# A change to a kernel

A Trainium2 kernel in raw Bass. Each change is traced through the code before it is run; then its result is given, and at the end why.

## The inputs

From the reference program:

~~~python
D_MODEL = 1024
BATCH = 1
SEQ = 256
DEPTH = 2
DEC_BATCH = 8
DEC_SEQ = 1
PAST_LEN = 2048
PAGE_SIZE = 128
HEAD_SIZE = 64
N_HEADS = D_MODEL // HEAD_SIZE
DECAY_LORA = 64
AAA_LORA = 64
GATE_LORA = 128
CONV_WIDTH = 31
D_FF = ((8 * D_MODEL // 3 + 127) // 128) * 128
N_EXPERTS = 8
TOP_K = 2
D_FF_EXPERT = D_FF // 2
N_RWKV = (DEPTH + 1) // 2
N_CONV = DEPTH // 2
RMS_EPS = 1e-6
LN_EPS = 1e-5
GN_EPS = 64e-5
kernel_name = "rwkv7_conformer_conv_hybrid_adaln_step"
~~~

The reference program's inputs, by name, type and shape:

~~~text
x_prompt: float32 [1, 256, 1024]
x_sample: float32 [8, 1, 1024]
state_wkv: float32 [1, 8, 16, 64, 64]
state_shift: float32 [1, 8, 1024]
state_conv: float32 [1, 8, 30, 1024]
c_prompt: float32 [1, 1024]
c_sample: float32 [8, 1024]
ada_w: float32 [2, 1024, 6144]
ada_b: float32 [2, 6144]
norm_mix_g: float32 [2, 1024]
norm_ffn_g: float32 [2, 1024]
rw_mu: float32 [1, 6, 1024]
rw_wr: float32 [1, 1024, 1024]
rw_wk: float32 [1, 1024, 1024]
rw_wv: float32 [1, 1024, 1024]
rw_wo: float32 [1, 1024, 1024]
rw_w0: float32 [1, 1024]
rw_w1: float32 [1, 1024, 64]
rw_w2: float32 [1, 64, 1024]
rw_a0: float32 [1, 1024]
rw_a1: float32 [1, 1024, 64]
rw_a2: float32 [1, 64, 1024]
rw_g1: float32 [1, 1024, 128]
rw_g2: float32 [1, 128, 1024]
rw_kk: float32 [1, 1024]
rw_ka: float32 [1, 1024]
rw_rk: float32 [1, 16, 64]
rw_lnx_g: float32 [1, 1024]
rw_lnx_b: float32 [1, 1024]
cv_pw1_w: float32 [1, 1024, 2048]
cv_pw1_b: float32 [1, 2048]
cv_dw_w: float32 [1, 31, 1024]
cv_dw_b: float32 [1, 1024]
cv_ln_g: float32 [1, 1024]
cv_ln_b: float32 [1, 1024]
cv_pw2_w: float32 [1, 1024, 1024]
cv_pw2_b: float32 [1, 1024]
ffn_w1: float32 [1, 1024, 2816]
ffn_w3: float32 [1, 1024, 2816]
ffn_w2: float32 [1, 2816, 1024]
moe_router_w: float32 [1, 1024, 8]
moe_router_b: float32 [1, 8]
moe_w1: float32 [1, 8, 1024, 1408]
moe_w3: float32 [1, 8, 1024, 1408]
moe_w2: float32 [1, 8, 1408, 1024]
final_g: float32 [1024]
final_ada_w: float32 [1024, 2048]
final_ada_b: float32 [2048]
~~~

## The kernel

This version passes the check below. Parts that the changes do not touch are left out, as marked.

~~~python
from contextlib import ExitStack
import concourse.bass as bass
from concourse import mybir
F32 = mybir.dt.float32
I32 = mybir.dt.int32
ALU = mybir.AluOpType
ACT = mybir.ActivationFunctionType
AX = mybir.AxisListType.X
D = 1024
NB = D // 128
SEQ = 256
NS = 8
T = SEQ + NS
NC = 1 + NS
# ... lines 15 to 21 stand in the diff
FE = 11
CAP = 96
NJ = NE + (2 * T) // CAP
# ... lines 25 to 50 left out
def build(nc, io):
    ctx = ExitStack()
    with ctx:
        arena = ctx.enter_context(nc.sbuf_tensor("arena", [128, 53100], F32))
        top = [0]
        def at(off, *shape):
            n = 1
            for s in shape:
                n *= s
            v = arena[:, off:off + n]
            if len(shape) == 2:
                v = v.rearrange("p (a b) -> p a b", a=shape[0])
            if len(shape) == 3:
                v = v.rearrange("p (a b c) -> p a b c", a=shape[0], b=shape[1])
            return v
        def keep(*shape):
            n = 1
            for s in shape:
                n *= s
            v = at(top[0], *shape)
            top[0] += n
            return v
# ... lines 73 to 76 left out
        ident = keep(128)
# ... lines 78 to 85 left out
        scanm = keep(T)
# ... lines 87 to 92 left out
        csil = keep(NB, NC)
        tg = keep(T)
        arow = keep(2, 512)
        id64 = keep(C)
        tri = keep(128)
        iota_c = keep(CAP)
        iota_e = keep(NE)
# ... lines 100 to 105 stand in the diff
        rt, vt, att, btt, ktt = (at(rw + 2112 * n, NB, T) for n in range(5))
        ck = rw + 5 * 2112
        assert ck + 2112 * 3 >= base + 12 * SLOT
# ... lines 109 to 120 left out
        sp0 = ck + 1024 * 19
        smp = at(sp0, 6 * NB, NS)
# ... lines 123 to 130 stand in the diff
        gg = at(ck + C * NB * 26, NB, T)
        hsum = at(ck + C * NB * 26 + 2112, NB, 16)
# ... lines 133 to 136 left out
        r2e = base + 12 * SLOT
        ff = at(r2e, NF, T)
        cvb = r2e + NF * T
        upad = at(cvb, NB, SEQ + CW - 1)
# ... lines 141 to 146 stand in the diff
        diag = at(r2e + 2 * T, NDG, 128)
        ring3 = [at(base + MSLOT * n, MSLOT) for n in range(FE)]
        mo = base + FE * MSLOT
# ... lines 150 to 154 left out
        selt = at(mo + 3072 + 1056 + 576, T)
        yout = at(mo + 3072 + 1056 + 576 + 264, D)
        mt0 = mo + 3072 + 1056 + 576 + 264 + 1024
        lg = at(mt0, 3, NE)
        sc1 = at(mt0 + 24, 3, NE)
        sc2 = at(mt0 + 48, 3, NE)
        oh1 = at(mt0 + 72, 3, NE)
        oh2 = at(mt0 + 96, 3, NE)
        msk = at(mt0 + 120, 3, NE)
        jr = at(mt0 + 144, 3, NJ + 1)
        jg = at(mt0 + 144 + 42, 3, NJ + 1)
# ... lines 166 to 168 left out
        pos = at(mt0 + 364, 16)
        jm = at(mt0 + 380, 16)
        rx = at(mt0 + 412, 3, 16)
        gx = at(mt0 + 460, 3, 16)
# ... lines 173 to 195 stand in the diff
        mslot_in = [ctx.enter_context(nc.semaphore(f"mslot_in{n}")) for n in range(FE)]
        cfull = [ctx.enter_context(nc.semaphore(f"chunk_bank_full{n}")) for n in range(4)]
        pfull = [ctx.enter_context(nc.semaphore(f"out_bank_full{n}")) for n in range(2)]
        pfree = [ctx.enter_context(nc.semaphore(f"out_bank_free{n}")) for n in range(2)]
        def wait(eng, name, val):
            if not (isinstance(val, int) and val <= 0):
                eng.wait_ge(sems[name], val)
        plan, n_first = plan_stream()
        piece_of, occupant, used = {}, {}, [0] * 12
        before = []
# ... lines 206 to 211 left out
        def pc(name, b, n=1):
            o = PCOL[name] + b
            return par[:, o:o + n]
# ... lines 215 to 257 left out
        def pwait_taken(eng, key):
            eng.wait_ge(pfree[pbank(key)[1]], pbank(key)[2])
        def consumed(eng, key):
# ... lines 261 to 269 left out
            elif kind == "up":
                eng.wait_ge(S("ff_up"), n + 1)
            elif kind == "pw1":
                eng.wait_ge(S("glu_mm"), n + 1)
# ... lines 274 to 279 stand in the diff
        def _(sp):
            sp.dma_start(csil[:, :, :], io["c"]).then_inc(S("c_in"), 16)
            for n, (key, w, s) in enumerate(plan):
                if before[n]:
                    consumed(sp, before[n])
                if n == n_first:
                    sp.wait_ge(cfull[gbank(NCH - 1, "S")[1]], gbank(NCH - 1, "S")[2])
                dst, _, _ = piece_of[key]
                src = io[key[0]] if key[0] == "g2" else io[key[0]][key[1]]
                sp.dma_start(dst, src).then_inc(slot_in[s], 16)
                if n == 1:
                    sp.dma_start(par, io["par"]).then_inc(S("par_in"), 16)
                    sp.dma_start(x[:, :, :], io["x"]).then_inc(S("x_in"), 16)
                    sp.dma_start(lo1[:, :, :], io["lo1"]).then_inc(S("lora_in"), 16)
                    sp.dma_start(lo2, io["lo2"]).then_inc(S("lora_in"), 16)
                    sp.dma_start(shf[:, :, :], io["shift"]).then_inc(S("shift_in"), 16)
# ... lines 296 to 301 stand in the diff
                    if s * SLOT < (f + 1) * MSLOT and f * MSLOT < (s + 1) * SLOT:
                        consumed(sp, last[s])
                if (f + 1) * MSLOT > 12 * SLOT:
# ... lines 305 to 312 stand in the diff
                    sp.dma_start(ring3[f], io["moe"][bass.ds(expert * FE + f, 1), :, :]
                                 .rearrange("a p n -> (a p) n")).then_inc(mslot_in[f], 16)
            with sp.Fori(1, NE) as j:
                stream(j, j)
            sp.wait_ge(S("joblist"), 1)
# ... lines 318 to 322 left out
            for n in range(NB):
                sp.wait_ge(S("hadd"), 4 * NB + n + 1)
                sp.wait_ge(S("hsamp"), 5)
                sp.dma_start(io["y"][:, n, :], scr[:, n, :]).then_inc(S("y_out"), 16)
            sp.wait_ge(S("y_out"), 16 * NB)
            sp.wait_ge(S("shift_o"), 16)
            sp.wait_ge(S("wkv_o"), 16)
            sp.wait_ge(S("s_out"), 16 * NB)
            sp.wait_ge(S("conv_o"), 32)
        @block.tensor
        def _(pe):
# ... lines 334 to 344 left out
            def ada(n, parts=(0, 1)):
                if n < 28:
                    wait(pe, "ada_row", n)
                    for kh in parts:
                        w = arrived(("ada", 2 * n + kh)).rearrange("p (k c) -> p k c", k=4)
                        for kb in range(4):
                            k = 4 * kh + kb
                            ins = pe.matmul(bank[6][0:NC, :], csil[:, k, :], w[:, kb, :], start=(k == 0),
                                            stop=(k == NB - 1))
                        ins.then_inc(S("ada_mm"), 1)
                if n and n != 4 and 1 in parts:
                    m = n - 1
                    pe.wait_ge(S("ada_row"), m + 1)
                    wait(pe, "ada_ev", m)
                    for j in range(4):
                        o = (m % 2) * 4 * NC + j * NC
                        ins = pe.transpose(bank[7][:, o:o + NC], arow[0:NC, m % 2, j * 128:(j + 1) * 128],
                                           ident[0:NC, 0:NC])
                    ins.then_inc(S("ada_tr"), 1)
            sums = [0]
            def channel_sum(src, ready, blocks=range(NB), b=bank[7]):
                for z, k in enumerate(blocks):
                    ready(k)
                    ins = pe.matmul(b[:, 128:128 + T], ones, src[:, k, :], start=(z == 0), stop=(z == NB - 1))
                ins.then_inc(S("norm_sum"), 1)
# ... lines 370 to 385 left out
                    pdone((nm, n), ins)
            def heads_sum(nm, src):
# ... lines 388 to 397 stand in the diff
            pe.wait_ge(S("ada_ev"), 3)
            for j in range(4):
                o = 4 * NC + j * NC
                ins = pe.transpose(bank[7][:, o:o + NC], arow[0:NC, 1, j * 128:(j + 1) * 128], ident[0:NC, 0:NC])
# ... lines 402 to 404 left out
            pe.wait_ge(S("lora_in"), 32)
# ... lines 406 to 412 left out
            for q, nm in enumerate("wa"):
                pwait_taken(pe, (("lw1", 0), ("la1", 0))[q])
# ... lines 415 to 417 left out
                                             ex[64 * q:64 * q + 64, 0, :], start=True, stop=True))
            pe.wait_ge(S("xi"), 4)
# ... lines 420 to 425 stand in the diff
            pe.wait_ge(S("xi"), 6)
# ... lines 427 to 448 left out
            def prod(c, nm):
# ... lines 450 to 453 left out
                if (c, nm) == (0, "Vtm"):
                    pwait_taken(pe, ("v", NB - 1))
                    pwait_taken(pe, ("v", NB - 2))
# ... lines 457 to 510 left out
            def hidden(nm, keyf, count, taken, full, ready):
                for n in range(count):
                    b, b2 = pstart((nm, n)), bank[4 + n % 2]
                    wait(pe, taken, n - 1)
# ... lines 515 to 524 left out
            for n in range(NB):
                b = pstart(("down", n))
                for hh in range(2):
                    w = arrived(("down", 2 * n + hh)).rearrange("p (k c) -> p k c", k=FE)
                    for k in range(FE):
                        if n == 0:
                            pe.wait_ge(S("ff_h"), FE * hh + k + 1)
# ... lines 532 to 536 left out
            for m in range(NB - NV):
                pwait_taken(pe, ("pw1", NV + m))
                for w in range(CW):
                    q = CW * m + w
                    if w == 0 or q in DIAGS:
                        pe.wait_ge(S("diag"), sum(d <= q for d in DIAGS))
                    ins = pe.matmul(bank[2 + m][:, 0:SEQ], diag[:, q % NDG, :], upad[:, NV + m, w:w + SEQ],
                                    start=(w == 0), stop=(w == CW - 1))
# ... lines 545 to 555 stand in the diff
            pe.wait_ge(S("router_in"), 32)
            ready = modulated(4)
            pwait_taken(pe, ("pw2", NB - 1))
            pwait_taken(pe, ("pw2", NB - 2))
# ... lines 560 to 567 left out
            for t, (a, b_) in enumerate(TOK):
                for g in range(2):
                    q = 2 * t + g
                    wait(pe, "tok_ev", q - 1)
# ... lines 572 to 586 left out
            def gather(j):
                pe.wait_ge(S("sel"), j + 1)
                for g in range(2):
                    for q in range(4):
                        for t, (a, b_) in enumerate(TOK):
                            ins = pe.matmul(bank[4 + g][:, CAP * q:CAP * q + CAP],
                                            htm[0:b_ - a, t, 128 * (4 * g + q):128 * (4 * g + q) + 128],
                                            sel[0:b_ - a, t, :], start=(t == 0), stop=(t == 2))
                    ins.then_inc(S("gath"), 1)
# ... lines 596 to 602 stand in the diff
                                    stop=(f == FE - 1))
                ins.then_inc(S("job"), 1)
            def job(j):
# ... lines 606 to 621 left out
                wait(pe, "scat_ev", j * NB)
                for t, (a, b_) in enumerate(TOK):
                    ins = pe.transpose(bank[7][0:CAP, a:b_], selg[0:b_ - a, t, :], ident[0:b_ - a, 0:b_ - a])
                ins.then_inc(S("sel_t"), 1)
# ... lines 626 to 634 stand in the diff
            with pe.Fori(1, NE) as j:
                job(j)
# ... lines 637 to 643 left out
        def _(act):
            A = act.activation
# ... lines 646 to 651 left out
            def ada(n):
                if n >= 28:
                    return
                act.wait_ge(S("ada_mm"), 2 * n + 2)
                wait(act, "ada_tr", n - 1)
                A(arow[0:NC, n % 2, :], bank[6][0:NC, :], ACT.Copy).then_inc(S("ada_row"), 1)
            def norm(i, sums, shift, dst, after=None):
                if i == 5:
                    act.wait_ge(S("x_new"), 1)
# ... lines 661 to 667 stand in the diff
                    A(scr[:, k, :], x[:, k, :], ACT.Square).then_inc(S("square"), 1)
            def root(i, sums):
# ... lines 670 to 672 left out
            def shifted(i, shift, dst):
                for k in range(NB):
                    act.wait_ge(S("hmul"), (i - 1) * NB + k + 1)
                    A(dst(k)[:, 0:SEQ], dst(k)[:, 0:SEQ], ACT.Identity, bias=mod[:, shift + k, 0:1])\
# ... lines 677 to 686 stand in the diff
            root(1, 1)
            ada(3)
            shifted(1, 0, hk)
            ada(4)
            ada(5)
            act.wait_ge(S("shb_ready"), 1)
            act.dma_start(io["shift_out"], shb[:, :, :]).then_inc(S("shift_o"), 16)
# ... lines 694 to 701 left out
            for n in range(NB):
                pcopy(("k", n), ktt[:, n, :])
                if n == 4:
                    act.wait_ge(S("p1_ready"), 1)
                    A(ex[:, :, :], cum[:, :, :], ACT.Exp).then_inc(S("expc"), 1)
                if n == 5:
                    A(lw[:, :, :], lw[:, :, :], ACT.Exp).then_inc(S("expc"), 1)
                if n == 6:
                    A(cum[:, :, :], cum[:, :, :], ACT.Exp, scale=-1.0).then_inc(S("expc"), 1)
# ... lines 711 to 724 left out
            for step in STEPS:
# ... lines 726 to 734 left out
                elif step[0] == "prod":
                    _, c, nm = step
                    if nm in COPY or nm == "Y":
                        b, i, u = gbank(c, nm)
                        act.wait_ge(cfull[i], u)
                        dst = yy[:, :, C * c:C * c + C] if nm == "Y" else COPY[nm]
                        dst = dst[c % 2] if isinstance(dst, list) else dst
# ... lines 742 to 747 stand in the diff
            act.wait_ge(S("gn_sum"), 1)
            A(gsd[0:16, :], bank[6][0:16, 0:T], ACT.Sqrt, bias=eps[0:16, 1:2], scale=1.0 / C).then_inc(S("gn_root"), 1)
            norm(2, 2, 24, hk, "wo")
            for n in range(NF):
                wait(act, "ff_h", n - 1)
                pcopy(("up", n), glf[:, n % 2, :], ACT.Silu)
            norm(3, 3, 48, hk, "down")
            for n in range(NB):
                act.wait_ge(S("glu_mm"), n + 1)
                if n >= 2:
                    pwait_taken(act, ("pw1", n - 2))
                A(gl[:, n % 2, :], bank[4 + n % 2][:, 0:T], ACT.Sigmoid, bias=pc("pw1_b", NB + n))\
                    .then_inc(S("glu_gate"), 1)
# ... lines 761 to 766 stand in the diff
                    .then_inc(S("conv_ev"), 1)
            act.wait_ge(S("norm_sum"), 4)
            A(rtmp, bank[7][:, 128:128 + T], ACT.Copy, scale=1.0 / D).then_inc(S("ln_mean"), 1)
            for n in range(NB):
                act.wait_ge(S("ln_centered"), n + 1)
                A(scr[:, n, :], zz[:, n, :], ACT.Square).then_inc(S("ln_square"), 1)
            act.wait_ge(S("norm_sum"), 5)
            A(rtmp, bank[7][:, 128:128 + T], ACT.Sqrt, bias=eps[:, 2:3], scale=1.0 / D).then_inc(S("ln_root"), 1)
# ... lines 775 to 780 left out
            for t, (a, b_) in enumerate(TOK):
                for g in range(2):
# ... lines 783 to 790 stand in the diff
                    A(h[:, 4 * g:4 * g + 4, 0:CAP], bank[4 + g][:, 0:4 * CAP].rearrange("p (a b) -> p a b", a=4),
                      ACT.Copy).then_inc(S("xe_ev"), 1)
            def job(j):
                for f in range(FE):
# ... lines 795 to 797 left out
                    else:
                        wait(act, "hev", j * FE + f - 1)
                    A(silm[:, f % 2, :], bank[f % 2][:, 0:CAP], ACT.Silu).then_inc(S("sil"), 1)
                act.wait_ge(S("job"), (j + 1) * FE)
                wait(act, "scat", j * NB)
                for o in range(2):
                    A(yout[0:CAP, 512 * o:512 * o + 512], bank[2 + o][0:CAP, :], ACT.Copy).then_inc(S("y_ev"), 1)
                gathered(j + 1)
                act.wait_ge(S("sel_t"), j + 1)
                A(selt[0:CAP, :], bank[7][0:CAP, 0:T], ACT.Copy).then_inc(S("selt_ev"), 1)
# ... lines 808 to 818 left out
        def _(dve):
            chain = [0]
            def link(ins):
                chain[0] += 1
                ins.then_inc(S("dve_chain"), 1)
                dve.wait_ge(S("dve_chain"), chain[0])
            TT, TS, STT = dve.tensor_tensor, dve.tensor_scalar, dve.scalar_tensor_tensor
            def bc(v, n):
                return v.unsqueeze(2).to_broadcast([v.shape[0], v.shape[1], n])
            def mid(v, n):
                return v.unsqueeze(1).to_broadcast([v.shape[0], n, v.shape[1]])
            def ada(n):
                if n:
                    m = n - 1
                    dve.wait_ge(S("ada_tr"), m + 1)
                    o = (m % 2) * 4 * NC
                    TT(mod[:, 4 * m:4 * m + 4, :], bank[7][:, o:o + 4 * NC].rearrange("p (a b) -> p a b", a=4),
                       bc(adab[:, 4 * m:4 * m + 4], NC), ALU.add).then_inc(S("ada_ev"), 1)
# ... lines 837 to 865 left out
            dve.wait_ge(S("consts"), 1)
# ... lines 867 to 870 left out
            dve.wait_ge(S("par_in"), 16)
            for n in range(4):
                ada(n)
            dve.wait_ge(S("x_in"), 16)
# ... lines 875 to 879 left out
            dve.wait_ge(S("shift_in"), 16)
            TT(xx[:, :, 0:SEQ], h[:, :, 0:SEQ], h[:, :, 1:SEQ + 1], ALU.subtract)
            TT(xx[:, :, SEQ:T], shf[:, :, :], h[:, :, SEQ + 1:T + 1], ALU.subtract).then_inc(S("xx"), 1)
            dve.wait_ge(S("xx"), 1)
            dve.tensor_copy(shb[:, :, :], h[:, :, SEQ:T + 1]).then_inc(S("shb_ready"), 1)
# ... lines 885 to 892 left out
            mixture(1, 4, None)
            ada(5)
# ... lines 895 to 900 stand in the diff
                ins = dve.tensor_tensor_scan(cum[:, n, :], scanm, lw[:, n, :], 0.0, ALU.mult, ALU.add)
            link(ins)
            TT(lw[:, :, :], cum[:, :, :], lw[:, :, :], ALU.subtract).then_inc(S("p1_ready"), 1)
            pwait_taken(dve, ("k", NB - 1))
            pwait_taken(dve, ("k", NB - 2))
# ... lines 906 to 912 left out
            pwait_taken(dve, ("kks", NB - 1))
            pwait_taken(dve, ("kks", NB - 2))
# ... lines 915 to 918 left out
            pwait_taken(dve, ("r", NB - 1))
            pwait_taken(dve, ("r", NB - 2))
            link(TT(tmp[:, :, :], rt[:, :, :], ktt[:, :, :], ALU.mult))
            TT(tmp[:, :, :], tmp[:, :, :], bc(pc("rk", 0, NB), T), ALU.mult).then_inc(S("rk_prod"), 1)
# ... lines 923 to 934 left out
            pwait_taken(dve, ("v", NB - 1))
# ... lines 936 to 982 left out
            dve.reciprocal(gsd[0:16, :], gsd[0:16, :]).then_inc(S("gn_rstd"), 1)
            for n in range(NB + 2):
# ... lines 985 to 987 left out
                if 1 <= n <= NB:
                    pwait_taken(dve, ("gnb", n - 1))
                    STT(oo[:, n - 1, :], yy[:, n - 1, :], pc("lnx_g", n - 1), bonus[:, n - 1, :], ALU.mult, ALU.add)\
                        .then_inc(S("gn_mid"), 1)
                if n >= 2:
                    if n == 2:
                        pwait_taken(dve, ("g2", NB - 1))
                        pwait_taken(dve, ("g2", NB - 2))
                    dve.wait_ge(S("gn_mid"), n - 1)
                    TT(oo[:, n - 2, :], oo[:, n - 2, :], gg[:, n - 2, :], ALU.mult).then_inc(S("gn_out"), 1)
# ... lines 998 to 1000 left out
            def x_done():
                dve.tensor_copy(eps[:, 3:4], x[:, NB - 1, T - 1:T]).then_inc(S("x_new"), 1)
            pwait_taken(dve, ("wo", NB - 1))
            pwait_taken(dve, ("wo", NB - 2))
            norm(2, 24, 32, pc("norm_ffn_g", 0, NB), lambda k: h[:, k, 1:T + 1], h[:, :, SEQ + 1:T + 1])
            for n in range(NF):
                pwait_taken(dve, ("up", n))
                dve.wait_ge(S("ff_up"), n + 1)
                TT(ff[:, n, :], bank[4 + n % 2][:, 0:T], glf[:, n % 2, :], ALU.mult).then_inc(S("ff_h"), 1)
# ... lines 1010 to 1012 left out
            pwait_taken(dve, ("down", NB - 1))
            pwait_taken(dve, ("down", NB - 2))
            norm(3, 48, 56, pc("norm_mix_g", NB, NB), lambda k: h[:, k, 1:T + 1], h[:, :, SEQ + 1:T + 1])
            dve.wait_ge(S("s_out"), 16 * NB)
            dve.wait_ge(S("wkv_o"), 16)
# ... lines 1018 to 1024 stand in the diff
                    n, w = taps[k]
                    if w == 0:
# ... lines 1027 to 1033 stand in the diff
                done[0] = upto
            for n in range(NB):
                dve.wait_ge(S("glu_gate"), n + 1)
                pwait_full(dve, ("pw1", n))
                b = pbank(("pw1", n))[0]
# ... lines 1039 to 1046 stand in the diff
            link(dve.tensor_reduce(smt[:, 0, :, :].rearrange("p a b -> p (a b)"), cprd[:, :, :], AX, ALU.add))
            TT(zz[:, :, SEQ:T], smt[:, 0, :, :], bc(pc("dw_b", 0, NB), NS), ALU.add).then_inc(S("conv_done"), 1)
            convolve(len(taps))
            dve.wait_ge(S("ln_mean"), 1)
# ... lines 1051 to 1056 stand in the diff
            dve.wait_ge(S("ln_centered"), NB)
            link(dve.reciprocal(rstd, rtmp))
            for n in range(NB):
                TT(zz[:, n, :], zz[:, n, :], rstd, ALU.mult).then_inc(S("ln_scaled"), 1)
# ... lines 1061 to 1063 left out
            pwait_taken(dve, ("pw2", NB - 1))
            pwait_taken(dve, ("pw2", NB - 2))
# ... lines 1066 to 1071 left out
            def best(src, m, oh):
# ... lines 1073 to 1075 left out
                link(dve.tensor_reduce(cur[:, 0:3], sc1[:, :, :], AX, ALU.max))
                link(TT(oh[:, :, :], sc1[:, :, :], bc(cur[:, 0:3], NE), ALU.is_equal))
            best(lg, mx[:, 0:3], oh1)
# ... lines 1079 to 1095 stand in the diff
            dve.tensor_copy(cnt, bank[0][:, 128:128 + NE])
            link(dve.tensor_copy(sc2[0:NS, 2:3, :], rk[0:NS, 2:3, 0:NE]))
            link(STT(sc1[:, :, :], sc2[:, :, :], BIG, msk[:, :, :], ALU.add, ALU.mult))
            link(TS(jr[:, :, 0:NE], sc1[:, :, :], -BIG, None, ALU.add))
            def pick(j):
                dve.tensor_copy(cur[:, 0:3].unsqueeze(2), jr[:, :, bass.ds(j, 1)]).then_inc(S("curr"), 1)
                dve.wait_ge(S("curr"), j + 1)
                for t in range(3):
# ... lines 1104 to 1109 stand in the diff
                ins = TS(flg[:, NE * k:NE * k + NE], cnt, float(CAP * (k + 1)), None, ALU.is_gt)
            link(ins)
# ... lines 1112 to 1124 left out
            def job(j):
                dve.tensor_copy(cur[:, 3:6].unsqueeze(2), jg[:, :, bass.ds(j, 1)]).then_inc(S("curg"), 1)
                dve.wait_ge(S("curg"), j + 1)
                wait(dve, "sel_t", j)
# ... lines 1129 to 1134 left out
                for f in range(FE):
                    dve.wait_ge(S("sil"), j * FE + f + 1)
# ... lines 1137 to 1143 stand in the diff
                TT(x[:, :, SEQ:T], smt[:, 0, :, :], x[:, :, SEQ:T], ALU.add).then_inc(S("x_job"), 1)
                dve.wait_ge(S("x_job"), j + 1)
# ... lines 1146 to 1155 left out
        def _(pool):
            chain = [0]
            def link(ins):
                chain[0] += 1
                ins.then_inc(S("pool_chain"), 1)
                pool.wait_ge(S("pool_chain"), chain[0])
            AS = pool.affine_select
            def where(out, src, base_, step, cm, op=ALU.is_ge, fill=0.0):
# ... lines 1164 to 1179 stand in the diff
                where(m_iu[p, :], m_iu[p, :], 0, 1, -1)
                link(pool.tensor_copy(id64[p, :], ident[p, 64 * q:64 * q + 64]))
            for m, w in ((m_pt, 16), (m_32t, 32)):
                v = m.rearrange("p (a b) -> p a b", b=w)
                o = ones.rearrange("p (a b) -> p a b", b=w)
                link(AS(out=v, in_=o, compare_op=ALU.is_ge, fill=0.0, base=0, pattern=[[-w, 128 // w], [0, w]],
                        channel_multiplier=1))
                link(AS(out=v, in_=v, compare_op=ALU.is_ge, fill=0.0, base=w - 1, pattern=[[w, 128 // w], [0, w]],
                        channel_multiplier=-1))
# ... lines 1189 to 1193 left out
            link(pool.tensor_tensor(m_32t, m_32t, m_pt, ALU.subtract))
            for m in (m_su, m_p, m_pt, m_32t, m_64t):
                ins = pool.tensor_copy(m[64:128, 0:C], m[64:128, C:2 * C])
# ... lines 1197 to 1205 stand in the diff
                return smp[:, k * NB + hp, :].unsqueeze(2).to_broadcast([128, NS, C])
            def load(hp):
                if hp >= 2:
                    pool.wait_ge(S("s_out"), 16 * (hp - 1))
                pool.dma_start(sst[hp % 2][:, :, :], io["state"][hp]).then_inc(S("s_in"), 16)
            def terms(hp):
# ... lines 1212 to 1215 left out
                TTp(sq1[:, :, :], s[:, :, :], vec(4, hp), ALU.mult).then_inc(S("s_terms"), 1)
# ... lines 1217 to 1221 left out
            for out, src, cm, step in ((hsum, ones.rearrange("p (a b) -> p a b", a=NB), 1, [[128, NB], [-C, 16]]),
                                       (hrep[0:16, :, :], hrep[0:16, :, :], -C, [[128, NB], [1, 128]])):
                link(AS(out=out, in_=src, compare_op=ALU.is_ge, fill=0.0, base=0, pattern=step, channel_multiplier=cm))
                ins = AS(out=out, in_=out, compare_op=ALU.is_ge, fill=0.0, base=C - 1,
                         pattern=[[-a, b] for a, b in step], channel_multiplier=-cm)
                if cm > 0:
                    link(ins)
            ins.then_inc(S("heads_ready"), 1)
            for step in STEPS:
                if step[0] == "sample_a":
# ... lines 1232 to 1235 left out
                    pwait_taken(pool, ("smp", 3 * hp))
                    pwait_taken(pool, ("smp", 3 * hp + 1))
# ... lines 1238 to 1244 left out
                    TTp(sq3[:, :, :], s[:, :, :], vec(0, hp), ALU.mult).then_inc(S("s_read"), 1)
                    pool.dma_start(io["state_out"][hp], s[:, :, :]).then_inc(S("s_out"), 16)
# ... lines 1247 to 1250 left out
            for q, end in zip(DIAGS, DIAGS[1:] + [CW * (NB - NV)]):
                for a, e in ((q, min(end, q - q % NDG + NDG)), (q - q % NDG + NDG, end)):
                    if a < e:
                        if a >= NDG:
                            pool.wait_ge(S("conv_mm"), (e - 1 - NDG) // CW + 1)
                        n = e - a
# ... lines 1257 to 1262 stand in the diff
def _rows(v):
    return v.reshape(-1, 128).T
# ... lines 1265 to 1267 left out
def _layout(np, a):
# ... lines 1269 to 1289 left out
    dw = f["cv_dw_w"][0].reshape(CW, NB, 128).transpose(2, 1, 0).reshape(128, NB * CW)
# ... lines 1291 to 1300 left out
_OUTS = {"y": (128, NB, T), "shift_out": (128, NB, NC), "wkv_out": (128, NB, C), "state_out": (NB, 128, NS, C),
         "convp": (128, NB, CW - 1), "convs": (128, NB * NS, CW - 1)}
def kernel(**inputs):
# ... lines 1304 to 1308 left out
    io = {k: nc.dram_tensor("in_" + k, a.shape, mybir.dt.from_np(a.dtype), kind="ExternalInput").ap()
          for k, a in arrays.items()}
    io.update({k: nc.dram_tensor("out_" + k, s, F32, kind="ExternalOutput").ap() for k, s in _OUTS.items()})
# ... lines 1312 to 1322 left out
~~~

## The check

Each version is built for the chip and then run in the instruction-level simulator with its race detector on. The run must end, and the outputs must be finite and agree with the reference within bounds. A version can fail by a data race, a semaphore race, a deadlock, NaN or inf, wrong values, a read of memory that it has not written, or a refusal by the build. The simulator fills memory that was never written with NaN and refuses most reads of bytes that still belong to an earlier tile. The race detector takes semaphore waits and drains, with what follows from them, as order. Queue order serves between TensorE's matmuls and transposes, except in the row-tile case below; on another engine it does not order a compute instruction's write after an earlier compute instruction's read, whatever the distance. It also counts as data races, when nothing orders them, two engines on one PSUM bank and 32-partition quadrant, reads included; two matmuls from different row tiles of one tiling mode into one bank and quadrant; and two Pool instructions in which different Q7 cores both read or both write the same 16 partitions, the cores being counted from each operand's start partition. A wait on an engine's compute instruction covers its earlier compute instructions. Most reads of SBUF or PSUM bytes last written under another tensor's name are refused, padding included.

## Change 1, to the kernel above

~~~diff
--- before.py
+++ after.py
@@ -15,7 +15,8 @@
 C = 64
 NCH = SEQ // C
 CW = 31
-TAPS = 15
+TAPS = 18
+NG = 1
 NV = 6
 NF = 22
 NE = 8
@@ -100,6 +101,9 @@
         eidx = keep(16)
         shb = keep(NB, NC)
         shf = keep(NB, NS)
+        rwt = keep(NB, NE)
+        rbr = keep(NE)
+        tset = keep(2)
         base = top[0]
         ring1 = [at(base + SLOT * n, SLOT) for n in range(4)]
         rw = base + 4 * SLOT
@@ -123,8 +127,7 @@
         sst = [at(sp0 + 384 + 512 * n, NS, C) for n in range(2)]
         sq1, sq2, sq3 = (at(sp0 + 384 + 1024 + 512 * n, NS, C) for n in range(3))
         ecl = at(sp0 + 384 + 2560, NB, NCH)
-        ysm = at(sp0 + 384 + 2560 + 32, NB, NS)
-        assert sp0 + 384 + 2560 + 32 + 64 <= 53100, sp0 + 3040
+        assert sp0 + 384 + 2560 + 32 <= 53100
         yy = h[:, :, 1:T + 1]
         bonus = scr
         oo, scr2 = (at(ck + 2112 * n, NB, T) for n in (4, 5))
@@ -141,6 +144,7 @@
         zz = at(cvb + NB * (SEQ + CW - 1), NB, T)
         cbuf = at(cvb + NB * (SEQ + CW - 1) + 2112, NB * NS, CW)
         cprd = at(cvb + NB * (SEQ + CW - 1) + 2112 + NB * NS * CW, NB * NS, CW)
+        gtap = at(cvb + NB * (SEQ + CW - 1) + 2112 + 2 * NB * NS * CW, 2, SEQ)
         glf = at(cvb, 2, T)
         gl = at(r2e, 2, T)
         NDG = (NF * T - 2 * T) // 128
@@ -173,23 +177,21 @@
         jt = at(mt0 + 508, 3, 16)
         jobf = at(mt0 + 556, 8)
         mx = at(mt0 + 564, 6)
-        rwt = at(mt0 + 572, NB, NE)
-        rbr = at(mt0 + 636, NE)
         silm = at(mt0 + 644, 2, CAP)
         assert mt0 + 644 + 192 <= 53100, mt0 + 964
         jobi = ctx.enter_context(nc.sbuf_tensor("jobi", [1, 8], I32))
         bank = [ctx.enter_context(nc.psum_tensor(f"bank{n}", [128, 512], F32)) for n in range(8)]
-        SEMS = """consts c_in csil par_in x_in lora_in shift_in conv_in router_in
+        SEMS = """consts masks c_in csil par_in x_in lora_in shift_in conv_in router_in
             ada_mm ada_row ada_tr ada_ev square norm_sum norm_root norm_rstd gain hmul hadd hsamp hscaled
             xx xi kk_sq kk_root rk_prod p1_ready expc zeros
             e_P e_PT e_M32 e_M64 e_U1 e_NT e_QBT e_QKT e_U2 e_U3 e_T4 e_U4 e_T5 e_U5 e_U6
             e_P2 e_P2T e_P4 e_P4T e_P8 e_Btm e_Ktm e_Vtm e_W e_W2 e_X e_SA e_Y e_S0
             s_in s_out s_terms s_read s_fold s_sq3
-            heads_ready gn_square gn_sum gn_root gn_rstd gn_mid gn_out ff_up ff_sil ff_h x_new glu_gate glu_mm conv_done tap diag conv_mm conv_ev
+            heads_ready gn_square gn_sum gn_root gn_rstd gn_mid gn_out ff_up ff_sil ff_h x_new glu_gate glu_mm conv_done tap tap_g tapped_g diag conv_mm conv_ev
             ln_mean ln_centered ln_square ln_root ln_scaled z_ready
             logits tokmajor tok_ev ranks_in ranked sel selg gath xe_ev w13 sil hev job y_ev sel_t selt_ev scat scat_ev
             curr curg x_job diff ediff joblist y_out shift_o wkv_o conv_o shb_ready
-            dve_chain pool_chain act_chain""".split()
+            table dve_chain pool_chain act_chain""".split()
         sems = {name: ctx.enter_context(nc.semaphore(name)) for name in SEMS}
         S = sems.__getitem__
         slot_in = [ctx.enter_context(nc.semaphore(f"slot_in{n}")) for n in range(12)]
@@ -274,6 +276,11 @@
             elif kind == "down":
                 pwait_full(eng, ("down", n // 2))
         DIAGS = sorted({CW * m for m in range(NB - NV)} | {q for q in range(NDG, CW * (NB - NV), NDG)})
+        TAPS_V = []
+        for n in range(NG, NV, 2):
+            TAPS_V += [(n + q, w) for w in range(CW) for q in range(min(2, NV - n))]
+        TAP_AT = {t: k for k, t in enumerate(TAPS_V)}
+        SCAT = (6, 2, 3, 7)
         TOK = [(0, 128), (128, 256), (256, T)]
         block = ctx.enter_context(nc.Block())
         @block.sync
@@ -296,6 +303,8 @@
                 if key == ("up", 8):
                     pwait_taken(sp, ("wo", NB - 1))
                     sp.dma_start(cbuf[:, :, 0:CW - 1], io["conv"]).then_inc(S("conv_in"), 16)
+                    sp.dma_start(rwt[:, :, :], io["rw"]).then_inc(S("router_in"), 16)
+                    sp.dma_start(rbr[0:1, :], io["rb"]).then_inc(S("router_in"), 16)
             last = {s: key for key, w, s in plan}
             for f in range(FE):
                 for s in range(12):
@@ -305,8 +314,6 @@
                     pwait_full(sp, ("pw2", NB - 1))
                     sp.wait_ge(S("conv_o"), 32)
                 sp.dma_start(ring3[f], io["moe"][f]).then_inc(mslot_in[f], 16)
-            sp.dma_start(rwt[:, :, :], io["rw"]).then_inc(S("router_in"), 16)
-            sp.dma_start(rbr[0:1, :], io["rb"]).then_inc(S("router_in"), 16)
             def stream(expert, j):
                 for f in range(FE):
                     sp.wait_ge(S("job"), (j - 1) * FE + f + 1)
@@ -388,10 +395,11 @@
                 for n in range(NB):
                     b = pstart((nm, n))
                     pdone((nm, n), pe.matmul(b[:, 0:T], bdones, src[:, n, :], start=True, stop=True))
+            pe.wait_ge(S("csil"), 1)
+            ada(0)
             pe.wait_ge(S("consts"), 1)
-            pe.wait_ge(S("csil"), 1)
-            for n in range(3):
-                ada(n)
+            ada(1)
+            ada(2)
             channel_sum(scr, squares(1), b=bank[5])
             ada(3)
             pe.wait_ge(S("ada_row"), 4)
@@ -420,6 +428,7 @@
             dense("k", lambda m: ("rkv", m), lambda k: xi[1][:, k, :])
             pe.wait_ge(S("xi"), 5)
             dense("r", lambda m: ("rkv", 4 + m), lambda k: xi[0][:, k, :], range(4))
+            pe.wait_ge(S("masks"), 1)
             pe.wait_ge(S("kk_sq"), 1)
             heads_sum("kks", scr)
             dense("r", lambda m: ("rkv", 4 + m), lambda k: xi[0][:, k, :], range(4, NB))
@@ -545,11 +554,13 @@
                 ins.then_inc(S("conv_mm"), 1)
             pe.wait_ge(S("conv_done"), 1)
             def convolved(k):
-                if k < NV:
-                    pe.wait_ge(S("tap"), (k // 2 + 1) * 2 * CW - 1 + k % 2)
+                if k < NG:
+                    pe.wait_ge(S("tap_g"), (k + 1) * CW)
+                elif k < NV:
+                    pe.wait_ge(S("tap"), TAP_AT[k, CW - 1] + 1)
                 else:
                     pe.wait_ge(S("conv_ev"), k - NV + 1)
-            channel_sum(zz, convolved, list(range(NV - 2)) + list(range(NV, NB)) + [NV - 2, NV - 1])
+            channel_sum(zz, convolved, list(range(NG, NV - 2)) + list(range(NV, NB)) + list(range(NG)) + [NV - 2, NV - 1])
             channel_sum(scr, lambda k: pe.wait_ge(S("ln_square"), k + 1))
             dense("pw2", lambda m: ("pw2", m), lambda k: zz[:, k, :], ready=lambda k: pe.wait_ge(S("z_ready"), k + 1))
             channel_sum(scr, squares(4))
@@ -596,7 +607,7 @@
             def down(j, f):
                 pe.wait_ge(S("hev"), j * FE + f + 1)
                 if f == 0:
-                    wait(pe, "y_ev", j * 2)
+                    wait(pe, "scat_ev", j * NB)
                 for o in range(2):
                     ins = pe.matmul(bank[2 + o][0:CAP, :], he[:, f, :],
                                     ring3[f][:, 2 * D + 512 * o:2 * D + 512 * o + 512], start=(f == 0),
@@ -626,9 +637,9 @@
                 pe.wait_ge(S("y_ev"), (j + 1) * 2)
                 pe.wait_ge(S("selt_ev"), j + 1)
                 for n in range(NB):
-                    if n >= 2:
-                        pe.wait_ge(S("scat_ev"), j * NB + n - 1)
-                    pe.matmul(bank[6 + n % 2][:, 0:T], yout[0:CAP, 128 * n:128 * n + 128], selt[0:CAP, :],
+                    if n >= 4:
+                        pe.wait_ge(S("scat_ev"), j * NB + n - 3)
+                    pe.matmul(bank[SCAT[n % 4]][:, 0:T], yout[0:CAP, 128 * n:128 * n + 128], selt[0:CAP, :],
                               start=True, stop=True).then_inc(S("scat"), 1)
             gather(0)
             job(0)
@@ -661,7 +672,13 @@
                 square(after)
                 root(i, sums)
                 shifted(i, shift, dst)
+            tables = [0]
+            def table(func):
+                wait(act, "table", tables[0])
+                tables[0] += 1
+                A(tset[:, 1:2], tset[:, 0:1], func).then_inc(S("table"), 1)
             def square(after):
+                table(ACT.Sqrt)
                 for k in range(NB):
                     if after:
                         pwait_taken(act, (after, k))
@@ -677,10 +694,10 @@
                         .then_inc(S("hadd"), 1)
             act.wait_ge(S("c_in"), 16)
             A(csil[:, :, :], csil[:, :, :], ACT.Silu).then_inc(S("csil"), 1)
+            hk = lambda k: h[:, k, 1:T + 1]
+            ada(0)
             act.wait_ge(S("consts"), 1)
-            hk = lambda k: h[:, k, 1:T + 1]
-            for n in range(2):
-                ada(n)
+            ada(1)
             act.wait_ge(S("x_in"), 16)
             square(None)
             ada(2)
@@ -742,6 +759,7 @@
                         A(dst[:, :, :], b.rearrange("p (a b) -> p a b", a=NB), ACT.Copy).then_inc(S("e_" + nm), 1)
             act.wait_ge(S("e_S0"), NCH + 1)
             act.dma_start(io["wkv_out"], s0st[:, :, :]).then_inc(S("wkv_o"), 16)
+            table(ACT.Sqrt)
             for n in range(NB):
                 pwait_taken(act, ("gnm", n))
                 A(scr2[:, n, :], yy[:, n, :], ACT.Square).then_inc(S("gn_square"), 1)
@@ -761,6 +779,7 @@
             pwait_taken(act, ("pw1", NB - 1))
             act.dma_start(io["convp"], upad[:, :, SEQ:SEQ + CW - 1]).then_inc(S("conv_o"), 16)
             act.dma_start(io["convs"], cbuf[:, :, 1:CW]).then_inc(S("conv_o"), 16)
+            table(ACT.Sqrt)
             for m in range(NB - NV):
                 act.wait_ge(S("conv_mm"), m + 1)
                 A(zz[:, NV + m, 0:SEQ], bank[2 + m][:, 0:SEQ], ACT.Identity, bias=pc("dw_b", NV + m))\
@@ -783,8 +802,9 @@
                     act.wait_ge(S("tokmajor"), 2 * t + g + 1)
                     A(htm[0:b_ - a, t, 512 * g:512 * g + 512], bank[2 + g][0:b_ - a, :], ACT.Copy)\
                         .then_inc(S("tok_ev"), 1)
+            table(ACT.Exp)
             act.wait_ge(S("diff"), 1)
-            A(sc2[:, :, 0:1], sc1[:, :, 0:1], ACT.Exp).then_inc(S("ediff"), 1)
+            A(mx[:, 3:6], mx[:, 3:6], ACT.Exp).then_inc(S("ediff"), 1)
             def gathered(j):
                 for g in range(2):
                     act.wait_ge(S("gath"), j * 2 + g + 1)
@@ -895,6 +915,7 @@
             mixture(2, 5, ("lw1", 0))
             mixture(3, 2, ("la1", 0))
             mixture(4, 0, ("lg1", 0))
+            dve.wait_ge(S("masks"), 1)
             pwait_taken(dve, ("w", NB - 1))
             link(TS(lw[:, :, :], lw[:, :, :], DECAY, None, ALU.mult))
             for n in range(NB):
@@ -1018,7 +1039,7 @@
             dve.memset(upad[:, :, 0:CW - 1], 0.0)
             dve.wait_ge(S("conv_in"), 16)
             dwp = par[:, PCOL["dw"]:PCOL["dw"] + NB * CW].rearrange("p (n w) -> p n w", n=NB)
-            taps = [(n + q, w) for n in range(0, NV, 2) for w in range(CW) for q in range(2)]
+            taps = TAPS_V
             done = [0]
             def convolve(upto):
                 for k in range(done[0], upto):
@@ -1027,7 +1048,7 @@
                         pwait_taken(dve, ("pw1", n))
                         ins = TS(zz[:, n, 0:SEQ], upad[:, n, 0:SEQ], dwp[:, n, 0:1], pc("dw_b", n), ALU.mult, ALU.add)
                     else:
-                        dve.wait_ge(S("tap"), k - 1)
+                        dve.wait_ge(S("tap"), TAP_AT[n, w - 1] + 1)
                         ins = STT(zz[:, n, 0:SEQ], upad[:, n, w:w + SEQ], dwp[:, n, w:w + 1], zz[:, n, 0:SEQ],
                                   ALU.mult, ALU.add)
                     ins.then_inc(S("tap"), 1)
@@ -1039,8 +1060,8 @@
                 STT(upad[:, n, CW - 1:CW - 1 + SEQ], b[:, 0:SEQ], pc("pw1_b", n), gl[:, n % 2, 0:SEQ], ALU.add, ALU.mult)
                 taken(("pw1", n))(STT(cbuf[:, n * NS:(n + 1) * NS, CW - 1], b[:, SEQ:T], pc("pw1_b", n),
                                       gl[:, n % 2, SEQ:T], ALU.add, ALU.mult))
-                if n:
-                    convolve(TAPS * n)
+                there = [k for k, (m, w) in enumerate(taps) if m > n] + [len(taps)]
+                convolve(max(done[0], min(there[0], TAPS * (n - NG + 1))))
             pwait_taken(dve, ("pw1", NB - 1))
             link(TT(cprd.rearrange("p (n b) w -> p n b w", n=NB), cbuf.rearrange("p (n b) w -> p n b w", n=NB),
                     dwp.unsqueeze(2).to_broadcast([128, NB, NS, CW]), ALU.mult))
@@ -1051,6 +1072,7 @@
             dve.wait_ge(S("conv_done"), 1)
             dve.wait_ge(S("tap"), len(taps))
             dve.wait_ge(S("conv_ev"), NB - NV)
+            dve.wait_ge(S("tap_g"), NG * CW)
             for n in range(NB):
                 TT(zz[:, n, :], zz[:, n, :], rtmp, ALU.subtract).then_inc(S("ln_centered"), 1)
             dve.wait_ge(S("ln_root"), 1)
@@ -1079,17 +1101,10 @@
             link(STT(sc2[:, :, :], oh1[:, :, :], -3e38, lg[:, :, :], ALU.mult, ALU.add))
             best(sc2, mx[:, 3:6], oh2)
             TT(msk[:, :, :], oh1[:, :, :], oh2[:, :, :], ALU.add).then_inc(S("ranks_in"), 1)
-            TT(sc1[:, :, 0], mx[:, 3:6], mx[:, 0:3], ALU.subtract).then_inc(S("diff"), 1)
-            dve.wait_ge(S("ediff"), 1)
-            link(TS(mx[:, 0:3], sc2[:, :, 0], 1.0, None, ALU.add))
-            link(dve.reciprocal(mx[:, 0:3], mx[:, 0:3]))
-            link(TT(mx[:, 3:6], mx[:, 0:3], sc2[:, :, 0], ALU.mult))
-            link(TT(oh1[:, :, :], oh1[:, :, :], bc(mx[:, 0:3], NE), ALU.mult))
-            link(TT(oh2[:, :, :], oh2[:, :, :], bc(mx[:, 3:6], NE), ALU.mult))
+            TT(mx[:, 3:6], mx[:, 3:6], mx[:, 0:3], ALU.subtract).then_inc(S("diff"), 1)
             dve.memset(jg[:, :, :], 0.0)
             dve.memset(jr[:, :, :], -BIG)
             link(dve.memset(sc2[:, :, :], 0.0))
-            link(TT(jg[:, :, 0:NE], oh1[:, :, :], oh2[:, :, :], ALU.add))
             dve.wait_ge(S("ranked"), 1)
             rk = bank[0][:, 64:112].rearrange("p (t e) -> p t e", t=3)
             dve.tensor_copy(sc2[:, 0:2, :], rk[:, 0:2, 0:NE])
@@ -1104,6 +1119,13 @@
                     ins = TS(sel[:, t, :], iota_c, cur[:, t:t + 1], None, ALU.is_equal)
                 ins.then_inc(S("sel"), 1)
             pick(0)
+            dve.wait_ge(S("ediff"), 1)
+            link(TS(mx[:, 0:3], mx[:, 3:6], 1.0, None, ALU.add))
+            link(dve.reciprocal(mx[:, 0:3], mx[:, 0:3]))
+            link(TT(mx[:, 3:6], mx[:, 0:3], mx[:, 3:6], ALU.mult))
+            link(TT(oh1[:, :, :], oh1[:, :, :], bc(mx[:, 0:3], NE), ALU.mult))
+            link(TT(oh2[:, :, :], oh2[:, :, :], bc(mx[:, 3:6], NE), ALU.mult))
+            link(TT(jg[:, :, 0:NE], oh1[:, :, :], oh2[:, :, :], ALU.add))
             for k in range(2):
                 TS(rx[:, :, NE * k:NE * k + NE], sc1[:, :, :], -float(CAP * (k + 1)), None, ALU.add)
                 dve.tensor_copy(gx[:, :, NE * k:NE * k + NE], jg[:, :, 0:NE])
@@ -1137,7 +1159,7 @@
                     TT(he[:, f, :], bank[f % 2][:, CAP:2 * CAP], silm[:, f % 2, :], ALU.mult).then_inc(S("hev"), 1)
                 for n in range(NB):
                     dve.wait_ge(S("scat"), j * NB + n + 1)
-                    b = bank[6 + n % 2]
+                    b = bank[SCAT[n % 4]]
                     STT(x[:, n, 0:SEQ], b[:, 0:SEQ], mod[:, 88 + n, 0:1], x[:, n, 0:SEQ], ALU.mult, ALU.add)
                     TT(smt[:, 0, n, :], b[:, SEQ:T], mod[:, 88 + n, 1:NC], ALU.mult).then_inc(S("scat_ev"), 1)
                 dve.wait_ge(S("scat_ev"), j * NB + NB)
@@ -1164,16 +1186,18 @@
                 pat = [[step, out.shape[1]]] if isinstance(step, int) else step
                 link(AS(out=out, in_=src, compare_op=op, fill=fill, base=base_, pattern=pat, channel_multiplier=cm))
             pool.memset(ones, 1.0)
+            pool.memset(tset, 1.0)
+            link(pool.memset(ident, 0.0))
+            where(ident, ident, 0, -1, 1, ALU.not_equal, 1.0)
+            pool.memset(shb[:, 0, 0:1], 0.0).then_inc(S("consts"), 1)
             pool.memset(bdones, 0.0)
             pool.memset(m_iu, 1.0)
-            pool.memset(scanm, 1.0)
-            link(pool.memset(ident, 0.0))
+            link(pool.memset(scanm, 1.0))
             for q in range(2):
                 link(pool.memset(bdones[64 * q:64 * q + 64, 64 * q:64 * q + 64], 1.0))
             for c in range(NCH):
                 pool.memset(scanm[:, C * c:C * c + 1], 0.0)
             link(pool.memset(scanm[:, SEQ:T], 0.0))
-            where(ident, ident, 0, -1, 1, ALU.not_equal, 1.0)
             where(tri, ones, -1, 1, -1)
             for q in range(2):
                 p = slice(64 * q, 64 * q + 64)
@@ -1197,9 +1221,9 @@
             link(ins)
             pool.iota(iota_c, pattern=[[1, CAP]], base=0, channel_multiplier=0, allow_small_or_imprecise_dtypes=True)
             pool.iota(iota_e, pattern=[[-1, NE]], base=NE, channel_multiplier=0, allow_small_or_imprecise_dtypes=True)
-            link(pool.iota(eidx, pattern=[[0, 2], [1, NE]], base=0, channel_multiplier=0,
-                           allow_small_or_imprecise_dtypes=True))
-            pool.memset(arow[:, 0, 0:1], 0.0).then_inc(S("consts"), 1)
+            pool.iota(eidx, pattern=[[0, 2], [1, NE]], base=0, channel_multiplier=0,
+                      allow_small_or_imprecise_dtypes=True).then_inc(S("masks"), 1)
+            pool.wait_ge(S("masks"), 1)
             pool.wait_ge(S("zeros"), 1)
             TTp = pool.tensor_tensor
             def vec(k, hp):
@@ -1257,6 +1281,24 @@
                         ins = TTp(diag[:, a % NDG:a % NDG + n, :], ident.unsqueeze(1).to_broadcast([128, n, 128]),
                                   pdw[:, NV * CW + a:NV * CW + e].unsqueeze(2).to_broadcast([128, n, 128]), ALU.mult)
                 ins.then_inc(S("diag"), 1)
+                if q == DIAGS[0]:
+                    for n in range(NG):
+                        pwait_taken(pool, ("pw1", n))
+                        for w in range(CW):
+                            k = n * CW + w
+                            if k >= 2:
+                                pool.wait_ge(S("tap_g"), k - 1)
+                            pool.tensor_scalar(gtap[:, k % 2, :], upad[:, n, w:w + SEQ], pc("dw", k),
+                                               pc("dw_b", n) if w == 0 else 0.0, ALU.mult, ALU.add)\
+                                .then_inc(S("tapped_g"), 1)
+                            pool.wait_ge(S("tapped_g"), k + 1)
+                            z = zz[:, n, 0:SEQ]
+                            if w == 0:
+                                ins = pool.tensor_copy(z, gtap[:, k % 2, :])
+                            else:
+                                pool.wait_ge(S("tap_g"), k)
+                                ins = TTp(z, z, gtap[:, k % 2, :], ALU.add)
+                            ins.then_inc(S("tap_g"), 1)
 def _blocks(w):
     k, n = w.shape
     return w.reshape(k // 128, 128, n // 128, 128).transpose(2, 1, 0, 3)
~~~

### Trace

1. The diff, in order.
 - Constants: `TAPS` 15→18, new `NG = 1`.
 - `rwt`, `rbr`, `tset` join the `keep` area (64+8+2 words); the old `rwt`/`rbr` and `ysm` go.
 - `gtap` (2×256 words) follows `cprd`.
 - Semaphores `masks`, `tap_g`, `tapped_g`, `table` are added.
 - `TAPS_V`, `TAP_AT` and `SCAT = (6, 2, 3, 7)` are added.
 - SP: the router loads move to the `("up", 8)` point.
 - PE: `ada(0)` precedes the `consts` wait; a `masks` wait is added; `convolved` and the channel order change; `down` waits on `scat_ev`; scatter uses four banks.
 - ACT: dummy `table` activations, an earlier `ada(0)`, and `Exp` in place in `mx[:, 3:6]`.
 - DVE: tap order, the `tap_g` wait, gate arithmetic moved behind `pick(0)`, scatter banks.
 - Pool: `consts` fires early, `masks` late; channel block 0 is convolved there.

2. Early constants. Before `consts`, Pool writes `ones`, `tset`, `ident`, linking the memset and the `affine_select`, then increments on `pool.memset(shb[:, 0, 0:1], 0.0)`. Is a reader of another mask let through early? PE uses `ident` and `ones` up to the k/r dense products; `bdones` is first read in `heads_sum("kks")`, after `pe.wait_ge(S("masks"), 1)`. DVE reads `scanm` in the scan, after its own `masks` wait; `iota_c` comes much later. The masks increment sits on the last `iota`, and a wait on it covers earlier Pool work. The `shb` word is rewritten by DVE only after DVE's `consts` wait. The writer of `eps` is in omitted lines; nothing printed puts it on Pool. No fault here.

3. Does `ada(0)` before `consts` read an unset byte? With n = 0 it multiplies `csil` by the weights into bank 6, with no transpose. ACT copies bank 6 to `arow[.,0]` after `ada_mm` ≥ 2. Pool's old memset of `arow` is gone, so no write collides. `ada(1)`, the first transpose, follows `consts`. Closed.

4. `table` reads `tset[:, 0:1]` and writes `tset[:, 1:2]`. Its first call is in `square(None)`, after ACT's `consts` wait, and `pool.memset(tset, 1.0)` precedes that increment. Call t waits `table` ≥ t, which orders the repeated write. Sqrt(1) and Exp(1) are finite. Closed.

5. DVE taps. `TAPS_V` pairs (1,2) as k = 0..61, (3,4) as 62..123, and 5 alone as 124..154. For a pair, `TAP_AT[n, w-1] + 1` is k-1, the completion of tap k-2; for block 5 it is k. Both give the in-place predecessor. The limits per n: n=0 → min(0,0)=0; n=1 → min(1,18)=1; n=2 → min(62,36)=36; n=3 → min(63,54)=54; n=4 → min(124,72)=72; n=5 → 90; 6 → 108; 7 → 126; then 155. Is a block read before its `upad` is built? (4,0) is k=63, run at n=4; (5,0) is k=124, run at n=7. Both are built by then.

6. Pool convolution of block 0. `pwait_taken(pool, ("pw1", 0))` waits for DVE's `cbuf` write, which follows the `upad` write and the zero memset. For k = 0, 1, `gtap[0]`, `gtap[1]` are written and each is waited for through `tapped_g` ≥ k+1. At k=2 the wait `tap_g` ≥ 1 covers tap 0's read of slot 0; the add waits `tap_g` ≥ 2. At k=30, `tap_g` ≥ 29 covers tap 28 and ≥ 30 covers the running sum. `pc("dw", k)` matches the host's block-major layout, `n*CW+w`. All operands are SBUF, legal for Pool, and every operand spans the same partitions.

7. Does that loop deadlock with the diagonals? `NDG` = 5280//128 = 41, so `DIAGS` = {0, 31, 41}. The loop runs after the first diag increment and needs only block 0's gated input, which PE produces before its diagonal matmuls. Diag 2 follows; diag 3 waits `conv_mm` ≥ 1, and that product needs only diag 1. No cycle.

8. `gtap` memory. With a slot of 2048 words, as the `ada` view of 4×512 implies, `cvb` is base+30384 and `gtap` is base+38752..39264. This overlaps `sst` (from base+38592). State output still reads `sst` by DMA: DVE waits `s_out` ≥ 128 before clearing `upad`, so Pool's later write is ordered. `selt` and `yout` reuse the bytes after the chain `tap_g` → DVE/PE → ACT. Closed.

9. Readers of block 0. PE sums blocks 1,2,3,6,7,0,4,5, eight in all, waiting `tap_g` ≥ 31 for block 0. DVE waits `tap` ≥ 155, `conv_ev` ≥ 2 and `tap_g` ≥ 31 before centering. The centering write follows `ln_mean`, hence PE's read. Ordered.

10. Space. The sample-state end moves by 74-64 = +10 words, and the MoE end by +74. By these offsets the former ends at base+41184 and the latter at base+40620, so the first governs. Whether 10 words still fit under 53100 depends on omitted `keep` lines; the total cannot be formed. The assertion remains as a small risk.

11. Router load. `rwt`, `rbr` now have bytes of their own with no earlier user, so the DMAs need no wait. PE still waits 32, the full count of both.

12. Gate arithmetic. `diff` is now written in place into `mx[:, 3:6]`; ACT exponentiates after `diff`; DVE next touches `mx` after `ediff`. In between, memsets touch `jg`, `jr`, `sc2`, and `pick(0)` touches `cur`, `jr`, `sel`. `sc2` no longer carries the exponential, so clearing it early is safe. `oh1` is scaled after its read for `msk` was covered by links. `jg` is linked before `gx` copies it. The results are e/(1+e) and 1/(1+e), as before.

13. Scatter banks. n = 0..7 use 6,2,3,7,6,2,3,7. At n=4 the wait is 8j+1, evacuation of n=0; at n=7 it is 8j+4, evacuation of n=3. Banks 2 and 3 hold `yout` sums first; PE waits `y_ev` ≥ 2(j+1) before scattering. Bank 7's transposed selector is covered by `selt_ev`. Can `down` of job j+1 overwrite unread banks 2 or 3? `wait(pe, "scat_ev", j * NB)` demands all eight evacuations. The transpose into bank 7 has the same wait, and n=0 of the next job follows it. DVE, PE and ACT never share a bank unordered, as the Trainium skill's page "PSUM — Partial Sum Buffer" requires by bank and quadrant.

14. Weighing. No printed line breaks an order or a value. The riskiest new access is Pool's `gtap` on old `sst` bytes together with its in-place `zz[:, 0]`; the `s_out` wait ahead of DVE's `upad` clear, and the `tap_g` waits, close it. What remains is the unformed space total and the omitted `eps` writer. A pass is forecast.

Verdict before the run: it passes the check (chance of passing: 79 in 100).

### Result

The version passed the check.

## Why change 1 passed

A near version was refused by the build:

~~~text
ValueError: I-8732: Engine Pool is invalid for TensorScalarPtr instruction. Must be DVE. A scalar_tensor_tensor runs only on the Vector engine (DVE), and the compiler refuses the program. Use nc.vector.scalar_tensor_tensor
  line 1333, in kernel: build(nc, io)
  line 1165, in build: @block.gpsimd
  line 1279, in _: ins = pool.scalar_tensor_tensor(zz[:, n, 0:SEQ], u, c, zz[:, n, 0:SEQ], ALU.mult, ALU.add)
~~~

From that version to this one (the hunks that bear on the fault; 17 others are left out):

~~~diff
--- before.py
+++ after.py
@@ -143,4 +145,5 @@
         cbuf = at(cvb + NB * (SEQ + CW - 1) + 2112, NB * NS, CW)
         cprd = at(cvb + NB * (SEQ + CW - 1) + 2112 + NB * NS * CW, NB * NS, CW)
+        gtap = at(cvb + NB * (SEQ + CW - 1) + 2112 + 2 * NB * NS * CW, 2, SEQ)
         glf = at(cvb, 2, T)
         gl = at(r2e, 2, T)
@@ -187,9 +188,9 @@
             e_P2 e_P2T e_P4 e_P4T e_P8 e_Btm e_Ktm e_Vtm e_W e_W2 e_X e_SA e_Y e_S0
             s_in s_out s_terms s_read s_fold s_sq3
-            heads_ready gn_square gn_sum gn_root gn_rstd gn_mid gn_out ff_up ff_sil ff_h x_new glu_gate glu_mm conv_done tap tap_g diag conv_mm conv_ev
+            heads_ready gn_square gn_sum gn_root gn_rstd gn_mid gn_out ff_up ff_sil ff_h x_new glu_gate glu_mm conv_done tap tap_g tapped_g diag conv_mm conv_ev
             ln_mean ln_centered ln_square ln_root ln_scaled z_ready
             logits tokmajor tok_ev ranks_in ranked sel selg gath xe_ev w13 sil hev job y_ev sel_t selt_ev scat scat_ev
             curr curg x_job diff ediff joblist y_out shift_o wkv_o conv_o shb_ready
-            dve_chain pool_chain act_chain""".split()
+            table dve_chain pool_chain act_chain""".split()
         sems = {name: ctx.enter_context(nc.semaphore(name)) for name in SEMS}
         S = sems.__getitem__
@@ -1272,10 +1286,17 @@
                         pwait_taken(pool, ("pw1", n))
                         for w in range(CW):
-                            u, c = upad[:, n, w:w + SEQ], pc("dw", n * CW + w)
+                            k = n * CW + w
+                            if k >= 2:
+                                pool.wait_ge(S("tap_g"), k - 1)
+                            pool.tensor_scalar(gtap[:, k % 2, :], upad[:, n, w:w + SEQ], pc("dw", k),
+                                               pc("dw_b", n) if w == 0 else 0.0, ALU.mult, ALU.add)\
+                                .then_inc(S("tapped_g"), 1)
+                            pool.wait_ge(S("tapped_g"), k + 1)
+                            z = zz[:, n, 0:SEQ]
                             if w == 0:
-                                ins = pool.tensor_scalar(zz[:, n, 0:SEQ], u, c, pc("dw_b", n), ALU.mult, ALU.add)
+                                ins = pool.tensor_copy(z, gtap[:, k % 2, :])
                             else:
-                                pool.wait_ge(S("tap_g"), n * CW + w)
-                                ins = pool.scalar_tensor_tensor(zz[:, n, 0:SEQ], u, c, zz[:, n, 0:SEQ], ALU.mult, ALU.add)
+                                pool.wait_ge(S("tap_g"), k)
+                                ins = TTp(z, z, gtap[:, k % 2, :], ALU.add)
                             ins.then_inc(S("tap_g"), 1)
 def _blocks(w):
~~~

The likeliest place to break was Pool's convolution of block 0. DVE does each later tap in one `STT`, multiplying `upad` by a weight and adding `zz`. The near version gave Pool the same operation, `pool.scalar_tensor_tensor(zz[:, n, 0:SEQ], u, c, zz[:, n, 0:SEQ], ALU.mult, ALU.add)`. The build refused it: "Engine Pool is invalid for TensorScalarPtr instruction. Must be DVE". That rule comes from the message.

This version splits the tap into `pool.tensor_scalar(gtap[:, k % 2, :], ...)` and `TTp(z, z, gtap[:, k % 2, :], ALU.add)`. Its pass shows that the build accepts both on Pool.

The split adds a two-slot buffer, which the code orders:
- `pool.wait_ge(S("tapped_g"), k + 1)` finishes the product before the add reads it.
- `pool.wait_ge(S("tap_g"), k - 1)` finishes tap k-2's read before its slot is rewritten.
- `pool.wait_ge(S("tap_g"), k)` orders the running sum.

`gtap` also lies on old `sst` bytes. DVE's `dve.wait_ge(S("s_out"), 16 * NB)` precedes its clear of `upad`, and Pool starts only after DVE has gated block 0. No run shows the result of dropping any of these waits; not run.

On a chip. No chip run of this version is shown, and a pass in the simulator leaves that open.

The trace in hindsight. The forecast was right. Step 6 decided the ordering of Pool's taps. Its legality remark, "All operands are SBUF, legal for Pool", is true, but it tests the memory and not whether Pool may run each instruction; the near version failed on exactly that.

No step's conclusion is false. Step 7 credits PE with block 0's gated input; PE makes the product, and DVE's `STT` writes the gated input to `upad`. Recounted: `NDG` 41 and `DIAGS` {0, 31, 41}; 155 taps; limits 0, 1, 36, 54, 72, 90, 108, 126; scatter waits 8j+1 and 8j+4; `gtap` 38752 to 39264 words past base.

Step 8's offsets, and step 10's sample-state end, rest on an inferred slot of 2048 words; step 10's MoE end rests on an inferred `MSLOT` of 3072. Step 2's `eps` writer and step 10's base lay in omitted lines. The result settles both: the space assertion held, and no early read of `eps` was reported.

To carry over. When work moves from the Vector engine to Pool, check that Pool may run each instruction at all, a fused `scalar_tensor_tensor` above all. If it is split through a small rotating buffer, check the wait before each read and before each slot's reuse.
